# A change to a kernel

A Trainium2 kernel in raw Bass. Each change is traced through the code before it is run; then its result is given, and at the end why.

## The inputs

From the reference program:

~~~python
D_MODEL = 1024
BATCH = 1
SEQ = 256
DEPTH = 2
MIX_WIDTH = D_MODEL
DN_HEAD_DIM = 128
DN_WIDTH = D_MODEL // 2
DN_HEADS = DN_WIDTH // DN_HEAD_DIM
SB_HEAD_DIM = 64
SB_WIDTH = MIX_WIDTH - DN_WIDTH
SB_HEADS = SB_WIDTH // SB_HEAD_DIM
CONV_K = 4
CHUNK = 64
SB_BLOCK = 128
D_FF = 2816
N_EXPERTS = 8
TOP_K = 2
D_FF_EXPERT = 3584
N_DENSE = (DEPTH + 1) // 2
N_MOE = DEPTH // 2
EPS = 1e-6
IN_SPLITS = (DN_WIDTH, DN_WIDTH, DN_WIDTH, DN_WIDTH, DN_HEADS, DN_HEADS, SB_WIDTH, SB_WIDTH, SB_WIDTH)
P_IN = sum(IN_SPLITS)
kernel_name = "hybrid_deltanet_stickbreaking_moe"
_drawn_inputs = setup_inputs
def setup_inputs(seed: int = 0) -> dict:
    key = jax.random.key(seed)
    ks = jax.random.split(key, 19)
    def normal(k, shape, scale):
        return jax.random.normal(k, shape, jnp.float32) * scale
    def gain(k, shape):
        return 1.0 + 0.05 * jax.random.normal(k, shape, jnp.float32)
    x = normal(ks[0], (BATCH, SEQ, D_MODEL), 1.0)
    norm_mix_pre = gain(ks[1], (DEPTH, D_MODEL))
    norm_mix_post = gain(ks[2], (DEPTH, D_MODEL))
    norm_ffn_pre = gain(ks[3], (DEPTH, D_MODEL))
    norm_ffn_post = gain(ks[4], (DEPTH, D_MODEL))
    w_in = normal(ks[5], (DEPTH, D_MODEL, P_IN), D_MODEL ** -0.5)
    conv_w = normal(ks[6], (DEPTH, CONV_K, 3 * DN_WIDTH), CONV_K ** -0.5)
    dn_a_log = jnp.log(jax.random.uniform(ks[7], (DEPTH, DN_HEADS), jnp.float32, 1.0, 16.0))
    dt = jnp.exp(jax.random.uniform(ks[8], (DEPTH, DN_HEADS), jnp.float32, math.log(1e-3), math.log(1e-1)))
    dn_dt_bias = dt + jnp.log(-jnp.expm1(-dt))
    dn_norm_w = gain(ks[9], (DEPTH, DN_HEAD_DIM))
    sb_norm_w = gain(ks[10], (DEPTH, SB_HEAD_DIM))
    w_out = normal(ks[11], (DEPTH, MIX_WIDTH, D_MODEL), MIX_WIDTH ** -0.5)
    ffn_w_gate = normal(ks[12], (N_DENSE, D_MODEL, D_FF), D_MODEL ** -0.5)
    ffn_w_up = normal(ks[13], (N_DENSE, D_MODEL, D_FF), D_MODEL ** -0.5)
    ffn_w_down = normal(ks[14], (N_DENSE, D_FF, D_MODEL), D_FF ** -0.5)
    router_w = normal(ks[15], (N_MOE, D_MODEL, N_EXPERTS), D_MODEL ** -0.5)
    moe_w_gate = normal(ks[16], (N_MOE, N_EXPERTS, D_MODEL, D_FF_EXPERT), D_MODEL ** -0.5)
    moe_w_up = normal(ks[17], (N_MOE, N_EXPERTS, D_MODEL, D_FF_EXPERT), D_MODEL ** -0.5)
    moe_w_down = normal(ks[18], (N_MOE, N_EXPERTS, D_FF_EXPERT, D_MODEL), D_FF_EXPERT ** -0.5)
    return {"x": x, "norm_mix_pre": norm_mix_pre, "norm_mix_post": norm_mix_post,
            "norm_ffn_pre": norm_ffn_pre, "norm_ffn_post": norm_ffn_post, "w_in": w_in,
            "conv_w": conv_w, "dn_a_log": dn_a_log, "dn_dt_bias": dn_dt_bias, "dn_norm_w": dn_norm_w,
            "sb_norm_w": sb_norm_w, "w_out": w_out, "ffn_w_gate": ffn_w_gate, "ffn_w_up": ffn_w_up,
            "ffn_w_down": ffn_w_down, "router_w": router_w, "moe_w_gate": moe_w_gate,
            "moe_w_up": moe_w_up, "moe_w_down": moe_w_down}
def setup_inputs(seed=0):
    import zlib
    import numpy as np
    out = dict(_drawn_inputs(seed))
    spreads = {}
    factors = {}
    for name, (base, spread) in spreads.items():
        noise = np.random.default_rng([zlib.crc32(name.encode()), seed]).standard_normal(out[name].shape)
        drawn = base * np.exp(spread * noise) if base else spread * noise
        out[name] = __import__('jax').numpy.asarray(drawn.astype(out[name].dtype))
    for name, factor in factors.items():
        out[name] = (out[name] * factor).astype(out[name].dtype)
    return out
~~~

## The kernel

This version passes the check below. Parts that the changes do not touch are left out, as marked.

~~~python
from contextlib import ExitStack
import numpy as np
import concourse.bass as bass
from concourse import mybir
F32 = mybir.dt.float32
BF16 = mybir.dt.bfloat16
I32 = mybir.dt.int32
ALU = mybir.AluOpType
ACT = mybir.ActivationFunctionType
AX_X = mybir.AxisListType.X
P = 128
D = 1024
KD = D // P
T = 256
TT = T // P
DEPTH = 2
DN_H, DN_D = 4, 128
DN_W = DN_H * DN_D
SB_H, SB_D = 8, 64
NPR = TT * DN_H
D_FF = 2816
N_EXP = 8
FF_E = 3584
EPS = 1e-6
SLOTS = 88
ROUND_LIMITS = (SLOTS, 2 * SLOTS)
# ... lines 27 to 34 left out
MOE_AT = tuple(sum(MOE_TILES[:c]) for c in range(MOE_CH))
# ... lines 36 to 47 left out
UNIT = 2048
N_OWN = NSLOT * SLOT // UNIT
N_UNIT = N_OWN + 4
# ... lines 51 to 62 left out
UNITS = {u: n for n, u in enumerate(unit_queue())}
LAST_UNIT = {}
for _u, _n in UNITS.items():
    LAST_UNIT[_u[:3]] = _n
# ... lines 67 to 73 stand in the diff
C_TRI = C_UINC + P
C_SB = C_TRI + P
C_LVL = C_SB + 3 * P
C_IOTA = C_LVL + LEVELS * P
C_W8 = C_IOTA + SLOTS
# ... lines 79 to 81 left out
CONV_ROWS = DEPTH * CONV_K * CONV_T
# ... lines 83 to 99 left out
def build(nc, x_in, consts, norm_mix_pre, norm_mix_post, norm_ffn_pre, norm_ffn_post, w_in, conv_w,
          dn_a_log, dn_dt_bias, dn_norm_w, sb_norm_w, w_out, ffn_gate, ffn_up, ffn_down, router_w,
          moe_gate, moe_up, moe_down, out):
    with ExitStack() as ctx:
        def sb(name, cols, dt=F32):
            return ctx.enter_context(nc.sbuf_tensor(name, [P, cols], dt))
        def sem(name):
            return ctx.enter_context(nc.semaphore(name))
        ps = ctx.enter_context(nc.psum_tensor("ps", [P, 8, 512], F32))
        def bank(b, n=1):
            return ps[:, b:b + n, :].rearrange("p b c -> p (b c)")
# ... lines 111 to 118 left out
        late = sb("late", (N_UNIT - N_OWN) * UNIT + 512)
# ... lines 120 to 128 left out
        DR_sb = sb("DR_sb", NPR * P)
        LT_sb = sb("LT_sb", NPR * P)
        AT_sb = sb("AT_sb", NPR * P)
        X_sb = sb("X_sb", NPR * P)
        XT_sb = sb("XT_sb", NPR * P)
# ... lines 134 to 137 left out
        sbe = sb("sbe", 3 * P)
# ... lines 139 to 141 left out
        rounds_i = sb("rounds_i", 1, I32)
        def v3(t, a, lo=0, n=None):
            n = n or t.shape[1] - lo
            return t[:, lo:lo + n].rearrange("p (a b) -> p a b", a=a)
        ident = cst[:, C_ID:C_ID + P]
# ... lines 147 to 149 left out
        ustrict = cst[:, C_SB:C_SB + P]
        ones = cst[:, C_SB + P:C_SB + 2 * P]
        iota = cst[:, C_IOTA:C_IOTA + SLOTS]
        w8 = cst[:, C_W8:C_W8 + N_EXP]
        xv = v3(x_sb, TT)
        hv = v3(h_sb, TT)
        hT = v3(hT_sb, KD)
        mixT = hT
        def wT(h):
            return (wT01, DR_sb, wT45, wpost)[h // 2][:, h % 2 * 3 * P:(h % 2 + 1) * 3 * P]
        qk = qk_sb[:, :].rearrange("p (h k t) -> p h k t", h=DN_H, k=2)
        vT = v3(X_sb, DN_H)
        bv = v3(bv_sb, NPR)
        kend = v3(kend_sb, DN_H)
        sq_v, sk_v = v3(sbq, 4), v3(sbk, 4)
        DR, LT, AT, X, XT = (v3(t, NPR) for t in (DR_sb, LT_sb, AT_sb, X_sb, XT_sb))
        DF = XT
        diag_g, diag_b = LT, AT
        BT = v3(BM, NPR, 0, NPR * P)
        M1 = v3(BM, NPR, NPR * P, NPR * P // 2)
        squares = v3(BM, 8)
        Vn = v3(Vn_sb, NPR)
        S = v3(SR, DN_H, 0, DN_H * P)
        RH1 = v3(SR, DN_H, DN_H * P, DN_H * P)
        zm = v3(sbz, 2)
# ... lines 175 to 182 stand in the diff
        def cols(n):
            at[0] += n
            return small[:, at[0] - n:at[0]]
        ssx, rsx, ssum = cols(2 * TT), cols(TT), cols(TT)
        mhalf = cols(16)
        negA = cols(2 * DN_H)
        nsum, rn = cols(16), cols(16)
        ba = cols(16)
        aa, sabs, sln, spl, g_log = cols(8), cols(8), cols(8), cols(8), cols(8)
        eb, beta = cols(8), cols(8)
        gsum = cols(16)
        gdiff, egl, kcoef = cols(4), cols(4), cols(4)
# ... lines 195 to 204 stand in the diff
        ffn_sg = v3(AT_sb, 4)
        moe_y = h_sb
        moe_yv = v3(h_sb, TT)
        xgT = [v3(wpost, KD, 0, KD * SLOTS), v3(AT_sb, KD, TT * SLOTS, KD * SLOTS)]
# ... lines 209 to 215 stand in the diff
        y_tok = BM[0:SLOTS, D:2 * D]
        yT = v3(hT_sb, KD, 0, KD * SLOTS)
        ring_landed = [sem(f"ring_landed{i}") for i in range(NSLOT)]
        ring_used = sem("ring_used")
        unit_landed = [sem(f"unit_landed{i}") for i in range(N_UNIT)]
        unit_used = sem("unit_used")
        x_landed = [sem(f"x_landed{t}") for t in range(TT)]
        consts_landed, rows_landed, heads_landed, router_landed = (
            sem(n) for n in ("consts_landed", "rows_landed", "heads_landed", "router_landed"))
        wpost_landed, wpostf_landed, out_landed = (sem(n) for n in ("wpost_landed", "wpostf_landed", "out_landed"))
        params_ps, params_ready, half_ready, expA, negA_ready = (
            sem(n) for n in ("params_ps", "params_ready", "half_ready", "expA", "negA_ready"))
        ss_ready, rstd_mean, rstd_ready, h_dve, h_act = (
            sem(n) for n in ("ss_ready", "rstd_mean", "rstd_ready", "h_dve", "h_act"))
        hT_ps, hT_dve, hT_act = (sem(n) for n in ("hT_ps", "hT_dve", "hT_act"))
        proj_done, conv_base, conv_taps, conv_silu, qk_squares, z_gate, ba_copied, sb_copied = (
            sem(n) for n in ("proj_done", "conv_base", "conv_taps", "conv_silu", "qk_squares", "z_gate",
                             "ba_copied", "sb_copied"))
        norms_ps, norms_sum, norms_ready, v_ps, kT_ps = (
            sem(n) for n in ("norms_ps", "norms_sum", "norms_ready", "v_ps", "kT_ps"))
        gate_in, gate_exp, gates_ready, gcum_ps, gcum_ready, gexp_ready, coef_ready, bv_ready, kend_ready = (
            sem(n) for n in ("gate_in", "gate_exp", "gates_ready", "gcum_ps", "gcum_ready", "gexp_ready",
                             "coef_ready", "bv_ready", "kend_ready"))
        diag_ready, bc_ps, decay_in, decay_exp, decay_ready, betadecay_ready, kk_ps, LT_ready, AT_ready = (
            sem(n) for n in ("diag_ready", "bc_ps", "decay_in", "decay_exp", "decay_ready",
                             "betadecay_ready", "kk_ps", "LT_ready", "AT_ready"))
        BT_ready, M1_ps, M1_ready, XM_ps, XTM_ps, X_ready, XT_ready = (
            sem(n) for n in ("BT_ready", "M1_ps", "M1_ready", "XM_ps", "XTM_ps", "X_ready", "XT_ready"))
        vnew_ps, vnew_ready, state_ps, state_ready, ks_ps, rhs1_ready, dno_ps = (
            sem(n) for n in ("vnew_ps", "vnew_ready", "state_ps", "state_ready", "ks_ps", "rhs1_ready", "dno_ps"))
        dn_out, dn_rstd_in, dn_rstd, mixed_dn = (sem(n) for n in ("dn_out", "dn_rstd_in", "dn_rstd", "mixed_dn"))
        sbz_ps, sbz_ready, sb_soft, sb_softplus, sb_keep, sbc_ps, sb_expo, sb_weight, sb_wmask, sbo_ps = (
            sem(n) for n in ("sbz_ps", "sbz_ready", "sb_soft", "sb_softplus", "sb_keep", "sbc_ps", "sb_expo",
                             "sb_weight", "sb_wmask", "sbo_ps"))
        sb_sq, sb_ss, sb_rstd_in, sb_rstd, mixed_sb = (
            sem(n) for n in ("sb_sq", "sb_ss", "sb_rstd_in", "sb_rstd", "mixed_sb"))
# ... lines 252 to 270 stand in the diff
            return ap.unsqueeze(1).broadcast_to([ap.shape[0], n, ap.shape[1]])
        def slot_of(n):
            return ring[:, (n % NSLOT) * SLOT:(n % NSLOT + 1) * SLOT]
# ... lines 274 to 281 left out
        def unit_of(n):
# ... lines 283 to 287 left out
            if i < 10:
                return late[:, (i - 6) * UNIT:(i - 5) * UNIT]
# ... lines 290 to 302 left out
        def per_round(r, n, a_round):
            return r * a_round + n
# ... lines 305 to 322 left out
        def half(h):
            return slice(h * 512, (h + 1) * 512)
# ... lines 325 to 332 left out
        def _(sp_):
# ... lines 334 to 345 left out
            def load_rows(n, ranges, src):
                free_slot(n)
                dst = in_cols(n, sum(b - a for a, b in ranges))
                src = src.rearrange("(k p) c -> p k c", p=P)
# ... lines 350 to 390 left out
            def moe_loads(r, first):
                for (kind, e, c, j), n in UNITS.items():
# ... lines 393 to 396 left out
                    if kind == "d":
                        lo = (MOE_AT[c] + 2 * j) * P
                        dst = down_unit(n)
                        src = moe_down[0, e][lo:lo + 2 * P, :].rearrange("(i p) d -> p i d", p=P)
                    else:
                        f = slice(MOE_AT[c] * P, (MOE_AT[c] + MOE_TILES[c]) * P)
                        ks = gate_ks(c, j)
                        dst = gate_unit(n, c)
                        src = (moe_gate if kind == "g" else moe_up)[0, e][ks.start * P:ks.stop * P, f]\
# ... lines 406 to 409 left out
            rounds = sp_.value_load(rounds_i[0:1, 0:1], min_val=1, max_val=3)
# ... lines 411 to 418 left out
        def _(pe):
            mm = nc.tensor.matmul
# ... lines 421 to 485 left out
            def sb_cumsum(L, h):
# ... lines 487 to 489 left out
                mm(o[:, P:2 * P], ones, sp[:, h % 2, 2 * P:3 * P], start=False, stop=True,
                   skip_group_check=True).then_inc(sbc_ps, 1)
# ... lines 492 to 696 left out
            def dense_ffn():
                n_mt = D_FF // P
                def gate_up(mt, tiles=None, parts=(0, 1)):
                    c, i = FIRST_FFN + mt // 2, mt % 2
                    chunk_landed(pe, c)
                    g, u, _ = gate_up_down(c)
                    if mt >= 4:
                        pe.wait_ge(hid_ready, mt - 3)
                    for which in parts:
                        w = (g, u)[which]
                        for t in (None,) if tiles is None else tiles:
                            lo, hi = (0, T) if t is None else (t * P, (t + 1) * P)
# ... lines 709 to 726 left out
                def last_downs():
                    for t in range(TT):
                        for mt in range(n_mt - 4, n_mt):
# ... lines 730 to 732 left out
                            for half in range(2):
                                if t == 1 and mt == n_mt - 1 and half == 1:
                                    transpose_h(2, 0)
                                ins = mm(bank(4 + 2 * t + half), ffn_hid[:, mt % 4, t * P:(t + 1) * P],
                                         d[:, mt % 2, half * 512:(half + 1) * 512],
# ... lines 738 to 754 left out
            rw = v3(routw, KD)
            for t in range(TT):
                if t:
# ... lines 758 to 788 stand in the diff
                pe.wait_ge(xg_ready, per_round(r, 2 * (e + 1), 2 * N_EXP))
                for t in range(TT):
                    ins = mm(bank(6)[0:SLOTS, t * P:(t + 1) * P], onehot[e % 2][:, t, :], ident_bf, start=True, stop=True)
                ins.then_inc(ohT_ps, 1)
            def landed(r, n):
                pe.wait_ge(unit_landed[n % N_UNIT], per_round(r, 16 * (n // N_UNIT + 1), 16 * ROUND_UNITS // N_UNIT))
            def m_in(r, kind, e, c):
                q = MOE_CH * e + c
                if kind == "g" and c == 0:
                    pe.wait_ge(xg_ready, per_round(r, 2 * (e + 1), 2 * N_EXP))
                if q:
                    pe.wait_ge(msg_ready if kind == "g" else mhid_ready, per_round(r, q, N_CHUNK))
                b = 0 if kind == "g" else 2
                for j in range(MOE_TILES[c] // 2):
# ... lines 803 to 805 left out
                    for i, k in enumerate(gate_ks(c, j)):
                        for m in range(MOE_TILES[c]):
                            o = bank(b + m // 4)[:, m % 4 * SLOTS:(m % 4 + 1) * SLOTS]
                            for lo in (0, P // 2):
                                ins = mm(o[lo:lo + P // 2, :], w[:, i, m * P + lo:m * P + lo + P // 2],
                                         xgT[e % 2][:, k, :], start=(k == 0 and m % 4 == 0), stop=(k == KD - 1),
                                         skip_group_check=True)
                    ins.then_inc(unit_used, 1)
            def m_down(r, e, c):
# ... lines 815 to 818 left out
                for j in range(MOE_TILES[c] // 2):
# ... lines 820 to 822 left out
                    for i in range(2):
                        first, last = c == 0 and j == 0 and i == 0, c == MOE_CH - 1 and j == MOE_TILES[c] // 2 - 1 and i == 1
                        for m in range(KD):
                            o = bank(4 + m // 4)[:, m % 4 * SLOTS:(m % 4 + 1) * SLOTS]
                            for lo in (0, P // 2):
                                ins = mm(o[lo:lo + P // 2, :], d[:, i, m * P + lo:m * P + lo + P // 2],
                                         moe_hid[:, 2 * j + i, :], start=(first and m % 4 == 0), stop=last,
                                         skip_group_check=True)
                    ins.then_inc(unit_used, 1)
            def y_transposes(r, e):
                pe.wait_ge(yT_act, per_round(r, e + 1, N_EXP))
                pe.wait_ge(yT_dve, per_round(r, e + 1, N_EXP))
                if e < N_EXP - 1:
                    pe.wait_ge(ohT_ready, per_round(r, e + 2, N_EXP))
                for m in range(KD):
                    ins = nc.tensor.transpose(bank(6 + m // 4)[0:SLOTS, m % 4 * P:(m % 4 + 1) * P], yT[:, m, :], ident)
                ins.then_inc(yT_ps, 1)
            def scatter(r, e, t):
                if t == 0:
                    pe.wait_ge(ohT_ready, per_round(r, e + 1, N_EXP))
                    pe.wait_ge(y_act, per_round(r, e + 1, N_EXP))
                    pe.wait_ge(y_dve, per_round(r, e + 1, N_EXP))
                elif e < N_EXP - 1:
                    pe.wait_ge(moe_acc[0], per_round(r, e + 1, N_EXP))
                for half in range(2):
# ... lines 848 to 857 stand in the diff
                        m_down(r, e - 1, MOE_CH - 1)
                    else:
                        onehot_transposes(r, 0)
# ... lines 861 to 871 left out
                    if e < N_EXP - 1:
                        gather(r, e + 1)
# ... lines 874 to 880 left out
                m_down(r, N_EXP - 1, MOE_CH - 1)
                y_transposes(r, N_EXP - 1)
                for t in range(TT):
# ... lines 884 to 889 stand in the diff
            nc.scalar.preload_act_table_set("natural_log_exp_and_others")
            act.dma_start(cst[:, 0:P], consts[:, 0:P]).then_inc(ident_landed, 16)
# ... lines 892 to 895 left out
            def pre_squares(u, t):
                for hf in range(2):
                    if u == 0:
# ... lines 899 to 905 stand in the diff
                A(hv[:, t, half(1)], xv[:, t, half(1)], ACT.Copy, scale=rsx[:, t:t + 1]).then_inc(h_act, 1)
            def hT_tiles(u, row, t):
# ... lines 908 to 910 left out
                for k in range(4, KD):
                    A(hT[:, k, t * P:(t + 1) * P], bank(2 * t + 1)[:, (k - 4) * P:(k - 3) * P], ACT.Copy,
                      scale=prm[:, CONV_ROWS + row + k:CONV_ROWS + row + k + 1]).then_inc(hT_act, 1)
            def post_squares(u, wait, src, t):
                wait(act, t)
# ... lines 916 to 929 stand in the diff
                return (qk[:, m, 1, :] if m < 4 else qk[:, m - 4, 0, :] if m < 8 else vT[:, m - 8, :])
            def mixer(L):
                if L == 0:
# ... lines 933 to 937 left out
                    A(negA, headp[:, 0:2 * DN_H], ACT.Exp).then_inc(expA, 1)
# ... lines 939 to 942 left out
                A(sabs, aa, ACT.Abs).then_inc(gate_exp, 1)
                A(eb, ba.rearrange("p (t c) -> p t c", t=TT)[:, :, 0:4], ACT.Exp, scale=-1.0).then_inc(gate_exp, 1)
                act.wait_ge(gate_exp, 4 * L + 1)
                A(sln, sabs, ACT.Exp, scale=-1.0).then_inc(gate_exp, 1)
                act.wait_ge(gate_exp, 4 * L + 3)
                A(sabs, sln, ACT.Ln, bias=1.0).then_inc(gate_exp, 1)
                def conv_first(m):
                    act.wait_ge(*step_sem(L, m + 1))
                    w3 = L * CONV_K * CONV_T + 3 * CONV_T + m
                    A(conv_dst(m), bank(step_bank(m + 1))[:, 0:T], ACT.Copy, scale=prm[:, w3:w3 + 1])\
# ... lines 953 to 976 left out
                def sb_copy(n):
                    kind, i = STEPS[n][0], STEPS[n][1]
                    act.wait_ge(*step_sem(L, n))
                    if kind == "sv":
                        dst, src = hv[:, i, DN_W:D], bank(step_bank(n))
                    else:
                        dst, src = (sq_v if kind == "sq" else sk_v)[:, i, :], bank(step_bank(n))[:, 0:T]
# ... lines 984 to 1023 left out
                A(Vn[:, 4:8, :], bank(0).rearrange("p (a b) -> p a b", a=4), ACT.Copy).then_inc(vnew_ready, 1)
                for t in range(TT):
                    act.wait_ge(sbo_ps, 2 * L + t + 1)
                    A((sbz, sbp)[t][:, 0:512], bank(6 + t), ACT.Square).then_inc(sb_sq, 1)
                for n, k, t, b in ((1, 4, 0, 4), (2, 4, 1, 6), (4, 0, 1, 3)):
                    act.wait_ge(mixT_ps, 4 * L + n)
                    col = CONV_ROWS + (R_SB if k else R_DN) + L
                    A(mixT[:, k:k + 4, t * P:(t + 1) * P], bank(b).rearrange("p (a b) -> p a b", a=4), ACT.Copy,
                      scale=prm[:, col:col + 1]).then_inc(mixT_act, 1)
# ... lines 1033 to 1035 left out
            def dense_ffn():
                for mt in range(D_FF // P):
                    act.wait_ge(gu_ps, mt + 1)
                    if mt >= 4:
                        act.wait_ge(hid_ready, mt - 3)
                    A(ffn_sg[:, mt % 4, :], bank(mt % 4)[:, 0:T], ACT.Silu).then_inc(sg_ready, 1)
                post_then_pre(1, ffn_through, R_MIX + KD)
# ... lines 1043 to 1062 stand in the diff
                act.wait_ge(ohT_ps, per_round(r, e + 1, N_EXP))
                A(onehotT[e % 2], bank(6)[0:SLOTS, 0:T], ACT.Copy).then_inc(ohT_ready, 1)
            def yT_copy(r, e):
                act.wait_ge(unit_used, per_round(r, LAST_UNIT["d", e, MOE_CH - 1] + 1, ROUND_UNITS))
                A(yT[:, 0:4, :], bank(4)[:, 0:4 * SLOTS].rearrange("p (a b) -> p a b", a=4), ACT.Copy).then_inc(yT_act, 1)
            def y_copy(r, e):
                act.wait_ge(yT_ps, per_round(r, e + 1, N_EXP))
                A(y_tok[:, 0:512], bank(6)[0:SLOTS, :], ACT.Copy).then_inc(y_act, 1)
            def m_silu(r, e, c):
                q = MOE_CH * e + c
                act.wait_ge(unit_used, per_round(r, LAST_UNIT["g", e, c] + 1, ROUND_UNITS))
                if q:
                    act.wait_ge(mhid_ready, per_round(r, q, N_CHUNK))
                A(by_bank(moe_sg, c), tiles_of(0, c), ACT.Silu).then_inc(msg_ready, 1)
            with act.Fori(0, rounds) as r:
# ... lines 1078 to 1091 left out
            for t in range(TT):
                post_squares(3, lambda eng, t: eng.wait_ge(moe_acc[t], rounds * N_EXP),
                             lambda t, hf: moe_yv[:, t, half(hf)], t)
        @block.vector
        def _(dve):
            V = nc.vector
            def normalise(u, t):
                dve.wait_ge(rstd_ready, TT * u + t + 1)
                V.tensor_scalar(hv[:, t, half(0)], xv[:, t, half(0)], rsx[:, t:t + 1], None, ALU.mult)\
                    .then_inc(h_dve, 1)
            def hT_tiles(u, row, t):
                dve.wait_ge(hT_ps, 2 * (TT * u + t) + 1)
                V.tensor_tensor(hT[:, 0:4, t * P:(t + 1) * P], bank(2 * t).rearrange("p (a b) -> p a b", a=4),
                                bcl(prm[:, CONV_ROWS + row:CONV_ROWS + row + 4], P), ALU.mult).then_inc(hT_dve, 1)
            def post_weight(u, through, source, w, t):
                through(dve, t)
# ... lines 1108 to 1120 stand in the diff
                    post_weight(u, through, bank_half, w, t)
                    residual(u, t)
                    normalise(u + 1, t)
                    hT_tiles(u + 1, row, t)
            def bank_half(t, hf):
                return bank(4 + 2 * t + hf)
# ... lines 1127 to 1340 left out
            def step(*independent):
                for ins in independent:
                    n[0] += 1
                    ins.then_inc(route_step, 1)
# ... lines 1345 to 1393 stand in the diff
                    V.tensor_tensor(xgT[e % 2][:, 4 * b:4 * b + 4, :],
                                    bank(6 + b)[:, 0:4 * SLOTS].rearrange("p (a b) -> p a b", a=4),
                                    bcl(wffn[:, 4 * b:4 * b + 4], SLOTS), ALU.mult).then_inc(xg_ready, 1)
            def yT_copy(r, e):
                dve.wait_ge(unit_used, per_round(r, LAST_UNIT["d", e, MOE_CH - 1] + 1, ROUND_UNITS))
                V.tensor_copy(yT[:, 4:8, :], bank(5)[:, 0:4 * SLOTS].rearrange("p (a b) -> p a b", a=4)).then_inc(yT_dve, 1)
            def y_copy(r, e):
# ... lines 1401 to 1413 stand in the diff
            def m_hidden(r, e, c):
                q = MOE_CH * e + c
                dve.wait_ge(unit_used, per_round(r, LAST_UNIT["u", e, c] + 1, ROUND_UNITS))
# ... lines 1417 to 1423 stand in the diff
                        yT_copy(r, e - 1)
                    m_hidden(r, e, 0)
# ... lines 1426 to 1433 stand in the diff
                    m_hidden(r, e, 2)
                    m_hidden(r, e, 3)
# ... lines 1436 to 1443 stand in the diff
                residual(3, t)
        @block.gpsimd
        def _(pool):
            G = nc.gpsimd
# ... lines 1448 to 1451 left out
            G.memset(mhalf, -0.5).then_inc(half_ready, 1)
            pool.wait_ge(half_ready, 1)
            def rsqrt(dst, src, scale, mid, done, n_mid):
                G.tensor_scalar(src, src, scale, EPS, ALU.mult, ALU.add).then_inc(mid, 1)
                pool.wait_ge(mid, n_mid)
                G.tensor_tensor(dst, src, mhalf[:, 0:src.shape[1]], ALU.pow).then_inc(done, 1)
            def row_rstd(n, t, parts, mid, done):
                pool.wait_ge(parts, 2 * n - 1)
                G.tensor_scalar(ssum[:, t:t + 1], ssx[:, 2 * t:2 * t + 1], EPS, None, ALU.add).then_inc(mid, 1)
                pool.wait_ge(parts, 2 * n)
                pool.wait_ge(mid, 2 * n - 1)
                G.tensor_tensor(ssum[:, t:t + 1], ssum[:, t:t + 1], ssx[:, 2 * t + 1:2 * t + 2], ALU.add)\
                    .then_inc(mid, 1)
                pool.wait_ge(mid, 2 * n)
                G.tensor_tensor(rsx[:, t:t + 1], ssum[:, t:t + 1], mhalf[:, 0:1], ALU.pow).then_inc(done, 1)
            def pre_rstd(u, t):
                row_rstd(TT * u + t + 1, t, ss_ready, rstd_mean, rstd_ready)
            def post_rstd_of(u, t):
                row_rstd(TT * u + t + 1, t, post_ss, post_mean, post_rstd)
            def post_then_pre(u):
# ... lines 1472 to 1477 stand in the diff
                        pre_rstd(0, t)
                    pool.dma_start(v3(routw, KD), router_w[0].rearrange("(k p) e -> p k e", p=P))\
                        .then_inc(router_landed, 16)
                pool.wait_ge(gcum_ready, L + 1)
                G.tensor_tensor(diag_g, bcm(ident, NPR), bcl(gsum[:, 0:8], P), ALU.mult).then_inc(diag_ready, 1)
                pool.wait_ge(decay_exp, L + 1)
                G.tensor_tensor(DR, DR, bcm(uinc, NPR), ALU.mult).then_inc(decay_ready, 1)
                for m in range(8):
                    pool.wait_ge(conv_silu, CONV_T * L + m + 1)
                    src = qk[:, m, 1, :] if m < 4 else qk[:, m - 4, 0, :]
                    if m == 0:
                        pool.wait_ge(params_ps, 1)
                    G.tensor_tensor(squares[:, m, :], src, src, ALU.mult).then_inc(qk_squares, 1)
                pool.wait_ge(norms_sum, L + 1)
                G.tensor_tensor(rn, nsum, mhalf, ALU.pow).then_inc(norms_ready, 1)
                pool.wait_ge(gates_ready, 5 * (L + 1))
                G.tensor_tensor(diag_b, bcm(ident, NPR), bcl(br, P), ALU.mult).then_inc(diag_ready, 1)
                pool.wait_ge(decay_ready, 2 * L + 1)
                pool.wait_ge(norms_ready, L + 1)
                G.tensor_tensor(DR, DR, bcl(rk, P), ALU.mult).then_inc(decay_ready, 1)
# ... lines 1498 to 1531 left out
                pool.dma_start(wpost[:, :], norm_mix_post[L].partition_broadcast(P)).then_inc(wpost_landed, 16)
                pool.wait_ge(dn_rstd_in, 3 * L + 1)
                G.tensor_scalar(dss, dss, 1.0 / DN_D, EPS, ALU.mult, ALU.add).then_inc(dn_rstd, 1)
# ... lines 1535 to 1555 stand in the diff
_INS = ["x", "norm_mix_pre", "norm_mix_post", "norm_ffn_pre", "norm_ffn_post", "w_in", "conv_w", "dn_a_log",
        "dn_dt_bias", "dn_norm_w", "sb_norm_w", "w_out", "ffn_w_gate", "ffn_w_up", "ffn_w_down", "router_w",
        "moe_w_gate", "moe_w_up", "moe_w_down"]
def constants():
# ... lines 1560 to 1570 left out
    c[:, C_IOTA:C_IOTA + SLOTS] = np.arange(SLOTS)
# ... lines 1572 to 1588 left out
~~~

## The check

Each version is built for the chip and then run in the instruction-level simulator with its race detector on. The run must end, and the outputs must be finite and agree with the reference within bounds. A version can fail by a data race, a semaphore race, a deadlock, NaN or inf, wrong values, a read of memory that it has not written, or a refusal by the build. The simulator fills memory that was never written with NaN and refuses most reads of bytes that still belong to an earlier tile.

## Change 1, to the kernel above

~~~diff
--- before.py
+++ after.py
@@ -67,7 +67,8 @@
 ROUND_UNITS = len(UNITS)
 assert ROUND_UNITS % N_UNIT == 0
 N_STEPS = 25
-ROUTE_GD = 15
+ROUTE_GD = 8
+RANK_UP = 1000.0
 LEVELS = 7
 C_ID = 0
 C_UINC = C_ID + P
@@ -175,8 +176,9 @@
         sp = v3(sbp, 2)
         dn_o = v3(LT_sb, TT)
         dn_sq = v3(AT_sb, TT)
-        post_tmp = (DR_sb, LT_sb)
-        act_junk = (XT_sb[:, :], X_sb[:, :])
+        late4 = v3(late, 4, 0, 4 * D)
+        post_tmp = ((DR_sb, LT_sb),) * 3 + ((late4[:, 0, :], late4[:, 1, :]),)
+        act_junk = ((XT_sb[:, :], X_sb[:, :]),) * 3 + ((late4[:, 2, :], late4[:, 3, :]),)
         rows = BM
         wpost_ffn = sbq[:, :]
         at = [0]
@@ -195,10 +197,10 @@
         eg, scoef, coefq, br = cols(8), cols(4), cols(8), cols(8)
         dss, drs = cols(8), cols(8)
         sss, srs = cols(16), cols(16)
-        lg, sel1, sel2, lg2, cand, sel, gate, rank = (cols(16) for _ in range(8))
-        m1, m2, mx, ge, gd, g1, g2 = (cols(2) for _ in range(7))
+        cand1, sel1, sel2, top, cand2, gate, rank = (cols(16) for _ in range(7))
+        small_bf = cols(8).bitcast(BF16)
+        mx1, mx2, ge, gd, g1, g2 = (cols(2) for _ in range(6))
         cmax, cgt, ctwo = cols(1), cols(1), cols(1)
-        cur_rank, cur_gate = cols(2 * TT), cols(2 * TT)
         assert at[0] <= 416
         rk, rq = rn[:, 0:8], rn[:, 8:16]
         ffn_hid = v3(LT_sb, 4)
@@ -209,7 +211,8 @@
         onehot = [v3(AT_sb[:, :].bitcast(BF16), TT, j * TT * SLOTS, TT * SLOTS) for j in range(2)]
         h_part = [v3(b[:, :].bitcast(BF16), TT) for b in (DR_sb, SR, XT_sb)]
         h_rest = v3(BM, TT)
-        ident_bf = sbe[:, 0:P // 2].bitcast(BF16)
+        ident_bf, ustrict_bf, ones_bf = (sbe[:, i * P // 2:(i + 1) * P // 2].bitcast(BF16) for i in range(3))
+        sel_bf = small_bf[:, 0:16]
         onehotT = [X_sb[0:SLOTS, j * T:(j + 1) * T] for j in range(2)]
         moe_sg = v3(BM, 8, 0, 8 * SLOTS)
         moe_hid = v3(LT_sb, 8, 0, 8 * SLOTS)
@@ -252,19 +255,22 @@
         mixT_ps, mixT_dve, mixT_act = (sem(n) for n in ("mixT_ps", "mixT_dve", "mixT_act"))
         out_t0, ffn_t0, ident_landed = (sem(n) for n in ("out_t0", "ffn_t0", "ident_landed"))
         ba_landed, q01_landed = (sem(n) for n in ("ba_landed", "q01_landed"))
-        part_ready, rest_ready, ident_ready = (sem(n) for n in ("part_ready", "rest_ready", "ident_ready"))
+        part_ready, rest_ready, ident_ready, iota_ready = (
+            sem(n) for n in ("part_ready", "rest_ready", "ident_ready", "iota_ready"))
         post_ss, post_mean, post_rstd, post_w, x_ready = (
             sem(n) for n in ("post_ss", "post_mean", "post_rstd", "post_w", "x_ready"))
         gu_ps, sg_ready, hid_ready, down_done = (sem(n) for n in ("gu_ps", "sg_ready", "hid_ready", "down_done"))
         router_ps, route_step, route_exp, sel_ready, rank_ps, rounds_ready, moe_zero = (
             sem(n) for n in ("router_ps", "route_step", "route_exp", "sel_ready", "rank_ps", "rounds_ready",
                              "moe_zero"))
-        cur_ready, onehot_ready, gather_ps, xg_ready, ohT_ps, ohT_ready = (
-            sem(n) for n in ("cur_ready", "onehot_ready", "gather_ps", "xg_ready", "ohT_ps", "ohT_ready"))
+        onehot_ready, gather_ps, xg_ready, ohT_ps, ohT_ready = (
+            sem(n) for n in ("onehot_ready", "gather_ps", "xg_ready", "ohT_ps", "ohT_ready"))
         msg_ready, mhid_ready, y_act, y_dve, scatter_ps = (
             sem(n) for n in ("msg_ready", "mhid_ready", "y_act", "y_dve", "scatter_ps"))
         yT_act, yT_dve, yT_ps = (sem(n) for n in ("yT_act", "yT_dve", "yT_ps"))
         moe_acc = [sem(f"moe_acc{t}") for t in range(TT)]
+        REST_AT = {(0, 1): 1, (0, 2): 2, (1, 1): 3, (1, 2): 4}
+        PART_AT = {(0, 0): 1, (0, 1): 2, (1, 0): 3, (0, 2): 4, (1, 1): 5, (1, 2): 6}
         def bcl(ap, n):
             return ap.unsqueeze(2).broadcast_to([ap.shape[0], ap.shape[1], n])
         def bcm(ap, n):
@@ -758,31 +764,45 @@
                     transpose_h(3, 1)
                 for k in range(KD):
                     hT_wait(3, t, k)
-                    ins = mm(bank(4)[:, t * 8:(t + 1) * 8], hT[:, k, t * P:(t + 1) * P], rw[:, k, :],
-                             start=(k == 0), stop=(k == KD - 1))
+                    for lo in (0, P // 2):
+                        ins = mm(bank(4)[lo:lo + P // 2, t * 8:(t + 1) * 8],
+                                 hT[:, k, t * P + lo:t * P + lo + P // 2], rw[:, k, :],
+                                 start=(k == 0), stop=(k == KD - 1), skip_group_check=True)
             ins.then_inc(router_ps, 1)
-            pe.wait_ge(sel_ready, 1)
+            pe.wait_ge(ident_ready, 3)
+            pe.wait_ge(sel_ready, TT)
             r5 = bank(5)
-            mm(r5[:, 0:8], ustrict, sel[:, 0:8], start=True, stop=True)
-            mm(r5[:, 8:16], ustrict, sel[:, 8:16], start=True, stop=False)
-            mm(r5[:, 8:16], ones, sel[:, 0:8], start=False, stop=True)
-            mm(r5[:, 16:24], ones, sel[:, 0:8], start=True, stop=False)
-            mm(r5[:, 16:24], ones, sel[:, 8:16], start=False, stop=True).then_inc(rank_ps, 1)
-            pe.wait_ge(rounds_ready, 1)
-            rounds = pe.value_load(rounds_i[0:1, 0:1], min_val=1, max_val=3)
+            mm(r5[:, 0:8], ustrict_bf, sel_bf[:, 0:8], start=True, stop=True)
+            mm(r5[:, 8:16], ustrict_bf, sel_bf[:, 8:16], start=True, stop=False)
+            mm(r5[:, 8:16], ones_bf, sel_bf[:, 0:8], start=False, stop=True)
+            mm(r5[:, 16:24], ones_bf, sel_bf[:, 0:8], start=True, stop=False)
+            mm(r5[:, 16:24], ones_bf, sel_bf[:, 8:16], start=False, stop=True).then_inc(rank_ps, 1)
+            def gather_part(j, k, t, n, start, stop):
+                return mm(bank(6 + k // 4)[:, (k % 4) * SLOTS:(k % 4 + 1) * SLOTS],
+                          h_part[n][:, t, k * P:(k + 1) * P], onehot[j][:, t, :],
+                          start=start, stop=stop, skip_group_check=True)
+            def first_gather():
+                pe.wait_ge(onehot_ready, TT)
+                for t, n in ((0, 0), (0, 1), (0, 2), (1, 0), (1, 1)):
+                    pe.wait_ge(part_ready, PART_AT[t, n])
+                    for k in range(KD):
+                        gather_part(0, k, t, n, t == 0 and n == 0 and k % 4 == 0, False)
+                for b in range(2):
+                    pe.wait_ge(part_ready, PART_AT[1, 2] + b)
+                    for k in range(4 * b, 4 * b + 4):
+                        ins = gather_part(0, k, 1, 2, False, True)
+                    ins.then_inc(gather_ps, 1)
             def gather(r, e):
                 j = e % 2
                 pe.wait_ge(onehot_ready, per_round(r, TT * (e + 1), TT * N_EXP))
-                if e >= 2:
+                if 2 <= e < N_EXP:
                     pe.wait_ge(moe_acc[1], per_round(r, e - 1, N_EXP))
                 elif e == 1:
                     pe.wait_ge(ohT_ready, per_round(r, 1, N_EXP))
                 for k in range(KD):
                     for t in range(TT):
-                        for n, part in enumerate(h_part):
-                            ins = mm(bank(6 + k // 4)[:, (k % 4) * SLOTS:(k % 4 + 1) * SLOTS],
-                                     part[:, t, k * P:(k + 1) * P], onehot[j][:, t, :],
-                                     start=(t == 0 and n == 0), stop=(t == 1 and n == 2))
+                        for n in range(3):
+                            ins = gather_part(j, k, t, n, t == 0 and n == 0, t == 1 and n == 2)
                     if k % 4 == 3:
                         ins.then_inc(gather_ps, 1)
             def onehot_transposes(r, e):
@@ -848,10 +868,10 @@
                     ins = mm(bank(scatter_bank(e, t) + half), onehotT[e % 2][:, t * P:(t + 1) * P],
                              y_tok[:, half * 512:(half + 1) * 512], start=True, stop=True)
                 ins.then_inc(scatter_ps, 1)
-            pe.wait_ge(part_ready, 3 * TT)
-            pe.wait_ge(ident_ready, 1)
+            first_gather()
+            pe.wait_ge(rounds_ready, 1)
+            rounds = pe.value_load(rounds_i[0:1, 0:1], min_val=1, max_val=3)
             with pe.Fori(0, rounds) as r:
-                gather(r, 0)
                 for e in range(N_EXP):
                     m_in(r, "g", e, 0)
                     if e:
@@ -884,6 +904,7 @@
                     scatter(r, N_EXP - 1, t)
                 for t in range(TT):
                     pe.wait_ge(moe_acc[t], per_round(r, N_EXP, N_EXP))
+                gather(r, N_EXP)
         @block.scalar
         def _(act):
             A = nc.scalar.activation
@@ -899,7 +920,7 @@
                         act.wait_ge(x_landed[t], 16)
                     else:
                         act.wait_ge(x_ready, 2 * (TT * (u - 1) + t) + hf + 1)
-                    A(act_junk[t][:, half(hf)], xv[:, t, half(hf)], ACT.Square, scale=D ** -0.5,
+                    A(act_junk[u][t][:, half(hf)], xv[:, t, half(hf)], ACT.Square, scale=D ** -0.5,
                       accum_out=ssx[:, 2 * t + hf:2 * t + hf + 1]).then_inc(ss_ready, 1)
             def normalise(u, t):
                 act.wait_ge(rstd_ready, TT * u + t + 1)
@@ -916,14 +937,28 @@
                 for hf in range(2):
                     if hf and u < 3:
                         act.wait_ge(post_w, 2 * (TT * u + t) + 1)
-                    A(act_junk[t][:, half(hf)], src(t, hf), ACT.Square, scale=D ** -0.5,
+                    A(act_junk[u][t][:, half(hf)], src(t, hf), ACT.Square, scale=D ** -0.5,
                       accum_out=ssx[:, 2 * t + hf:2 * t + hf + 1]).then_inc(post_ss, 1)
             def post_then_pre(u, wait, row):
                 for t in range(TT):
                     post_squares(u, wait, bank_half, t)
+                    if u == 2 and t:
+                        split(0, 1)
                     pre_squares(u + 1, t)
                     normalise(u + 1, t)
+                    if u == 2:
+                        split(t, 0)
                     hT_tiles(u + 1, row, t)
+            def split(t, n):
+                if n:
+                    act.wait_ge(rest_ready, REST_AT[t, n])
+                else:
+                    act.wait_ge(h_dve, TT * 3 + t + 1)
+                    act.wait_ge(h_act, TT * 3 + t + 1)
+                A(h_part[n][:, t, :], h_rest[:, t, :] if n else hv[:, t, :], ACT.Copy).then_inc(part_ready, 1)
+            def last_split(hf):
+                act.wait_ge(rest_ready, REST_AT[1, 2] + hf)
+                A(h_part[2][:, 1, half(hf)], h_rest[:, 1, half(hf)], ACT.Copy).then_inc(part_ready, 1)
             def bank_half(t, hf):
                 return bank(4 + 2 * t + hf)
             def conv_dst(m):
@@ -1043,20 +1078,12 @@
             mixer(0)
             dense_ffn()
             mixer(1)
-            def split(n, t):
-                if n:
-                    act.wait_ge(rest_ready, TT * (n - 1) + t + 1)
-                else:
-                    act.wait_ge(h_dve, TT * 3 + t + 1)
-                    act.wait_ge(h_act, TT * 3 + t + 1)
-                A(h_part[n][:, t, :], h_rest[:, t, :] if n else hv[:, t, :], ACT.Copy).then_inc(part_ready, 1)
-            for n in range(2):
-                for t in range(TT):
-                    split(n, t)
+            split(0, 2)
+            split(1, 1)
             act.wait_ge(route_step, ROUTE_GD)
             A(ge, gd, ACT.Exp).then_inc(route_exp, 1)
-            for t in range(TT):
-                split(2, t)
+            for hf in range(2):
+                last_split(hf)
             act.wait_ge(rounds_ready, 1)
             rounds = act.value_load(rounds_i[0:1, 0:1], min_val=1, max_val=3)
             def onehotT_copy(r, e):
@@ -1108,13 +1135,13 @@
                 for n, hf in enumerate((1, 0)):
                     if n and u < 3:
                         dve.wait_ge(post_ss, 2 * (TT * u + t) + 1)
-                    V.tensor_tensor(post_tmp[t][:, half(hf)], source(t, hf), w[:, half(hf)], ALU.mult)\
+                    V.tensor_tensor(post_tmp[u][t][:, half(hf)], source(t, hf), w[:, half(hf)], ALU.mult)\
                         .then_inc(post_w, 1)
             def residual(u, t):
                 dve.wait_ge(post_rstd, TT * u + t + 1)
                 dve.wait_ge(post_w, 2 * (TT * u + t + 1))
                 for hf in range(2):
-                    V.scalar_tensor_tensor(xv[:, t, half(hf)], post_tmp[t][:, half(hf)], rsx[:, t:t + 1],
+                    V.scalar_tensor_tensor(xv[:, t, half(hf)], post_tmp[u][t][:, half(hf)], rsx[:, t:t + 1],
                                            xv[:, t, half(hf)], ALU.mult, ALU.add).then_inc(x_ready, 1)
             def post_then_pre(u, through, w, row):
                 for t in range(TT):
@@ -1345,49 +1372,51 @@
                 dve.wait_ge(route_step, n[0])
             def tv(ap):
                 return ap.rearrange("p (t e) -> p t e", t=TT)
-            def first_max(src, best, chosen):
-                step(V.tensor_reduce(best, tv(src), AX_X, ALU.max))
-                step(V.tensor_tensor(tv(cand), tv(src), bcl(best, N_EXP), ALU.is_equal))
-                step(V.tensor_tensor(tv(cand), tv(cand), bcm(w8, TT), ALU.mult))
-                step(V.tensor_reduce(mx, tv(cand), AX_X, ALU.max))
-                step(V.tensor_tensor(tv(chosen), tv(cand), bcl(mx, N_EXP), ALU.is_equal))
+            def of(ap, t):
+                return ap[:, t * N_EXP:(t + 1) * N_EXP]
+            lgp = bank(4)[:, 0:2 * N_EXP]
             dve.wait_ge(router_ps, 1)
-            step(V.tensor_copy(lg, bank(4)[:, 0:16]))
-            step(V.tensor_reduce(m1, tv(lg), AX_X, ALU.max))
-            first_max(lg, m1, sel1)
-            step(V.scalar_tensor_tensor(lg2, sel1, -3.0e38, lg, ALU.mult, ALU.add))
-            step(V.tensor_reduce(m2, tv(lg2), AX_X, ALU.max))
-            first_max(lg2, m2, sel2)
-            V.tensor_tensor(sel, sel1, sel2, ALU.add).then_inc(sel_ready, 1)
-            step(V.tensor_tensor(gd, m2, m1, ALU.subtract))
+            step(*(V.max(of(top, t), of(lgp, t)) for t in range(TT)))
+            step(*(V.scalar_tensor_tensor(of(c, t), of(lgp, t), top[:, t * N_EXP + i:t * N_EXP + i + 1], w8,
+                                          ALU.is_equal, ALU.mult)
+                   for i, c in enumerate((cand1, cand2)) for t in range(TT)))
+            step(V.tensor_reduce(mx1, tv(cand1), AX_X, ALU.max),
+                 V.tensor_tensor(gd, top.rearrange("p (t e) -> p t e", t=TT)[:, :, 1:2].rearrange("p t e -> p (t e)"),
+                                 top.rearrange("p (t e) -> p t e", t=TT)[:, :, 0:1].rearrange("p t e -> p (t e)"),
+                                 ALU.subtract))
             assert n[0] == ROUTE_GD
-            dve.wait_ge(sel_ready, 1)
+            step(*(V.scalar_tensor_tensor(of(cand2, t), of(cand1, t), mx1[:, t:t + 1], of(cand2, t),
+                                          ALU.is_lt, ALU.mult) for t in range(TT)),
+                 *(V.tensor_scalar(of(sel1, t), of(cand1, t), mx1[:, t:t + 1], None, ALU.is_equal) for t in range(TT)))
+            step(V.tensor_reduce(mx2, tv(cand2), AX_X, ALU.max))
+            for t in range(TT):
+                V.scalar_tensor_tensor(of(sel_bf, t), of(cand2, t), mx2[:, t:t + 1], of(sel1, t),
+                                       ALU.is_equal, ALU.add).then_inc(sel_ready, 1)
+            dve.wait_ge(sel_ready, TT)
+            dve.wait_ge(rank_ps, 1)
+            step(V.scalar_tensor_tensor(rank, bank(5)[:, 0:16], RANK_UP, sel_bf, ALU.add, ALU.mult))
+            def hot(e):
+                j = e % 2
+                for t in range(TT):
+                    V.tensor_scalar(onehot[j][:, t, :], iota, rank[:, t * N_EXP + e:t * N_EXP + e + 1], None,
+                                    ALU.is_equal).then_inc(onehot_ready, 1)
+            dve.wait_ge(iota_ready, 1)
+            hot(0)
+            step(V.tensor_reduce(cmax, bank(5)[:, 16:24], AX_X, ALU.max))
+            step(V.tensor_scalar(cgt, cmax, float(ROUND_LIMITS[0]), None, ALU.is_gt),
+                 V.tensor_scalar(ctwo, cmax, float(ROUND_LIMITS[1]), 1.0, ALU.is_gt, ALU.add))
+            V.tensor_tensor(rounds_i[:, :], cgt, ctwo, ALU.add).then_inc(rounds_ready, 1)
+            dve.wait_ge(rounds_ready, 1)
+            rounds = dve.value_load(rounds_i[0:1, 0:1], min_val=1, max_val=3)
             dve.wait_ge(route_exp, 1)
             step(V.tensor_scalar(g1, ge, 1.0, None, ALU.add))
-            step(V.reciprocal(g1, g1))
+            step(V.reciprocal(g1, g1),
+                 *(V.tensor_scalar(of(sel2, t), of(cand2, t), mx2[:, t:t + 1], None, ALU.is_equal) for t in range(TT)))
             step(V.tensor_tensor(g2, g1, ge, ALU.mult))
             step(V.tensor_tensor(tv(sel1), tv(sel1), bcl(g1, N_EXP), ALU.mult),
                  V.tensor_tensor(tv(sel2), tv(sel2), bcl(g2, N_EXP), ALU.mult))
             step(V.tensor_tensor(gate, sel1, sel2, ALU.add))
-            dve.wait_ge(rank_ps, 1)
-            step(V.tensor_reduce(cmax, bank(5)[:, 16:24], AX_X, ALU.max),
-                 V.scalar_tensor_tensor(rank, bank(5)[:, 0:16], 1000.0, sel, ALU.add, ALU.mult))
-            step(V.tensor_scalar(cgt, cmax, float(ROUND_LIMITS[0]), None, ALU.is_gt),
-                 V.tensor_scalar(ctwo, cmax, float(ROUND_LIMITS[1]), 1.0, ALU.is_gt, ALU.add),
-                 V.tensor_scalar(rank, rank, -1000.0, None, ALU.add))
-            V.tensor_tensor(rounds_i[:, :], cgt, ctwo, ALU.add).then_inc(rounds_ready, 1)
-            dve.wait_ge(rounds_ready, 1)
-            rounds = dve.value_load(rounds_i[0:1, 0:1], min_val=1, max_val=3)
             wffn = prm[:, CONV_ROWS + R_FFN + KD:CONV_ROWS + R_FFN + 2 * KD]
-            def choose(r, e):
-                j = e % 2
-                cr, cg = cur_rank[:, j * TT:(j + 1) * TT], cur_gate[:, j * TT:(j + 1) * TT]
-                V.tensor_copy(cr, tv(rank)[:, :, e:e + 1].rearrange("p t e -> p (t e)")).then_inc(cur_ready, 1)
-                V.tensor_copy(cg, tv(gate)[:, :, e:e + 1].rearrange("p t e -> p (t e)")).then_inc(cur_ready, 1)
-                dve.wait_ge(cur_ready, per_round(r, 2 * (e + 1), 2 * N_EXP))
-                for t in range(TT):
-                    V.tensor_scalar(onehot[j][:, t, :], iota, cr[:, t:t + 1], None, ALU.is_equal)\
-                        .then_inc(onehot_ready, 1)
             def gathered(r, e):
                 for b in range(2):
                     dve.wait_ge(gather_ps, per_round(r, 2 * e + b + 1, 2 * N_EXP))
@@ -1401,13 +1430,12 @@
                 dve.wait_ge(yT_ps, per_round(r, e + 1, N_EXP))
                 V.tensor_copy(y_tok[:, 512:D], bank(7)[0:SLOTS, :]).then_inc(y_dve, 1)
             def accumulate(r, e):
-                j = e % 2
                 if e == 0:
                     dve.wait_ge(moe_zero, 1)
                 for t in range(TT):
                     dve.wait_ge(scatter_ps, per_round(r, TT * e + t + 1, TT * N_EXP))
                     V.scalar_tensor_tensor(moe_yv[:, t, :], bank(scatter_bank(e, t), 2),
-                                           cur_gate[:, j * TT + t:j * TT + t + 1], moe_yv[:, t, :],
+                                           gate[:, t * N_EXP + e:t * N_EXP + e + 1], moe_yv[:, t, :],
                                            ALU.mult, ALU.add).then_inc(moe_acc[t], 1)
                 for t in range(TT):
                     dve.wait_ge(moe_acc[t], per_round(r, e + 1, N_EXP))
@@ -1417,7 +1445,6 @@
                 dve.wait_ge(msg_ready, per_round(r, q + 1, N_CHUNK))
                 V.tensor_tensor(by_bank(moe_hid, c), by_bank(moe_sg, c), tiles_of(2, c), ALU.mult).then_inc(mhid_ready, 1)
             with dve.Fori(0, rounds) as r:
-                choose(r, 0)
                 gathered(r, 0)
                 for e in range(N_EXP):
                     if e:
@@ -1426,8 +1453,10 @@
                     if e:
                         y_copy(r, e - 1)
                         accumulate(r, e - 1)
-                    if e < N_EXP - 1:
-                        choose(r, e + 1)
+                    if e == N_EXP - 1:
+                        V.tensor_scalar(rank, rank, -float(SLOTS), None, ALU.add).then_inc(route_step, 1)
+                        dve.wait_ge(route_step, r + (n[0] + 1))
+                    hot((e + 1) % N_EXP)
                     m_hidden(r, e, 1)
                     if e < N_EXP - 1:
                         gathered(r, e + 1)
@@ -1436,8 +1465,6 @@
                 yT_copy(r, N_EXP - 1)
                 y_copy(r, N_EXP - 1)
                 accumulate(r, N_EXP - 1)
-                V.tensor_scalar(rank, rank, -float(SLOTS), None, ALU.add).then_inc(route_step, 1)
-                dve.wait_ge(route_step, r + (n[0] + 1))
             dve.wait_ge(wpostf_landed, 32)
             for t in range(TT):
                 post_weight(3, lambda eng, t: None, lambda t, hf: moe_yv[:, t, half(hf)], wpost_ffn, t)
@@ -1472,6 +1499,19 @@
                 for t in range(TT):
                     post_rstd_of(u, t)
                     pre_rstd(u + 1, t)
+                    if u == 2 and t == 0:
+                        rest(0, 1)
+            def rest(t, n):
+                pool.wait_ge(part_ready, PART_AT[t, n - 1])
+                if n > 1:
+                    pool.wait_ge(rest_ready, REST_AT[t, n - 1])
+                G.tensor_tensor(h_rest[:, t, :], h_rest[:, t, :] if n > 1 else hv[:, t, :], h_part[n - 1][:, t, :],
+                                ALU.subtract).then_inc(rest_ready, 1)
+            def last_rest(hf):
+                pool.wait_ge(part_ready, PART_AT[1, 1])
+                pool.wait_ge(rest_ready, REST_AT[1, 1])
+                G.tensor_tensor(h_rest[:, 1, half(hf)], h_rest[:, 1, half(hf)], h_part[1][:, 1, half(hf)],
+                                ALU.subtract).then_inc(rest_ready, 1)
             def mixer(L):
                 if L == 0:
                     for t in range(TT):
@@ -1535,21 +1575,23 @@
                 pool.wait_ge(dn_rstd, 2 * L + 1)
                 G.tensor_tensor(drs, dss, mhalf[:, 0:8], ALU.pow).then_inc(dn_rstd, 1)
                 pool.wait_ge(sbz_ps, SB_H * (L + 1))
+                if L == 1:
+                    for dst, src in ((ident_bf, ident), (ustrict_bf, ustrict), (ones_bf, ones)):
+                        G.tensor_copy(dst, src).then_inc(ident_ready, 1)
+                    G.tensor_scalar(iota, iota, RANK_UP, None, ALU.add).then_inc(iota_ready, 1)
                 pool.dma_start(wpost_ffn, norm_ffn_post[L].partition_broadcast(P)).then_inc(wpostf_landed, 16)
                 post_then_pre(2 * L)
             mixer(0)
             post_then_pre(1)
             mixer(1)
-            G.tensor_copy(ident_bf, ident).then_inc(ident_ready, 1)
-            for n in range(2):
-                for t in range(TT):
-                    pool.wait_ge(part_ready, TT * n + t + 1)
-                    if n:
-                        pool.wait_ge(rest_ready, t + 1)
-                    G.tensor_tensor(h_rest[:, t, :], h_rest[:, t, :] if n else hv[:, t, :], h_part[n][:, t, :],
-                                    ALU.subtract).then_inc(rest_ready, 1)
+            pool.wait_ge(h_dve, TT * 4)
+            rest(0, 2)
+            rest(1, 1)
+            pool.wait_ge(sel_ready, TT)
+            for hf in range(2):
+                last_rest(hf)
             pool.wait_ge(hT_ps, 2 * TT * 4)
-            pool.wait_ge(rest_ready, 2 * TT)
+            pool.wait_ge(rest_ready, REST_AT[1, 2] + 1)
             G.memset(moe_y[:, :], 0.0).then_inc(moe_zero, 1)
             for t in range(TT):
                 post_rstd_of(3, t)
~~~

### Trace

1. Hunks in order.
   - Constants: `ROUTE_GD = 8`, `RANK_UP = 1000.0`.
   - `post_tmp` and `act_junk` are indexed by `u`. Entry 3 lies in `late`, columns 0..4095.
   - Small columns are renamed, and `cur_rank`/`cur_gate` go.
   - `ustrict_bf` and `ones_bf` join `ident_bf` in `sbe`; `sel_bf` is new.
   - Semaphores: `iota_ready` is added, `cur_ready` removed, and `REST_AT`/`PART_AT` hold counts.
   - PE: router matmuls in halves (bank 4), bf16 rank matmuls (bank 5), `first_gather` before the loop (banks 6, 7), and `gather(r, N_EXP)` at the end of a round.
   - ACT: junk by `u`, splits interleaved into `post_then_pre(2)`.
   - DVE: routing through `V.max`, one-hots straight from `rank`, `hot` for the next round at e = 7.
   - Pool: `rest` interleaved, bf16 constants and the raised iota written inside `mixer(1)`.

2. Does the routing count match? The `V.max` step adds 2, the candidates 4, and `mx1` with `gd` 2. The total is 8, so the assert holds. Each `V.max` reads 8 PSUM values and writes 8 columns of `top`. Each candidate operation has one PSUM input plus `w8` in SBUF, which is legal.

3. Is the choice of two experts right? Without a tie, `cand1` holds the weight of the best expert and 0 elsewhere. At the second expert `cand1 < mx1` holds, so `cand2` keeps its weight. With a tie both arrays hold the same weights, and `is_lt` drops the one chosen first. `sel_bf` receives 0 or 1, exact in bf16. The small tile gives up more columns than it gains.

4. Ranks: a chosen token has 1000 + rank, an unchosen one 0, and iota runs 1000..1087. After one subtraction of 88 the unchosen value is -88, and the second block of ranks falls on 1000..1087. No false match arises. `hot(0)` follows the wait on `iota_ready`.

5. Loop counts. `hot(0)` gives `onehot_ready` 2 before the loop, then each round adds 16. `gather(0, 1)` waits for 4, `gather(0, 7)` for 16, and `gather(0, 8)` for 18 = 2 + 16. `gather_ps` stands at 2 after `first_gather`, 16 after `gather(0, 7)` and 18 after `gather(0, 8)`, and `gathered(1, 0)` waits for 17 and 18. The rank decrement comes after `hot(7)` was issued in trip e = 6, and its wait is `r + (n[0] + 1)`, one increment per round. These counts agree.

6. Parts. ACT issues (0,0), (0,1), (1,0), (0,2), (1,1), then two halves, so `part_ready` is 1..7, as `PART_AT` says. Pool issues (0,1), (0,2), (1,1), then two halves, so `rest_ready` is 1..5. Is there a cycle? `rest(0, 1)` waits for part 1, which needs `h_dve` and `h_act` at 7, both behind `pre_rstd(3, 0)`, already issued. `split(0, 1)` waits for rest 1. No cycle is found.

7. PSUM flags in `first_gather`: `start` is true only for k = 0 and k = 4 at t = 0, n = 0, once per bank. The Trainium skill's PSUM page says `first_mm` clears the bits of the whole bank over the quadrants written, and later writes onto clear bits overwrite. So k = 1..3 overwrite first and then add. In the loop form each k closes before the next start. The router halves lie in separate quadrants, and t = 1 starts after t = 0 is complete. Values hold. The final gather waits for both `moe_acc` counts, so banks 6 and 7 have been read.

8. `sbe` is now written in `mixer(1)` after `sbz_ps` reaches 16. Could head 7 still use `sbe`? `sbz_ps` alone would not order that. Pool has also waited on `dn_rstd_in`, whose sums need `Vn[:, 4:8, :]`, copied by ACT. That copy is printed late in ACT's mixer, just before the `sbo_ps` squares. If the `sbe` users are the ACT steps before it, the chain closes them. Those lines are left out, so a residual risk remains.

9. Where does entry 3 of the scratch get used? `post_squares(3, ...)` and `post_weight(3, ...)` come after the loop. By then every expert's units have been consumed by PE, as `moe_acc` shows, so `late` is free there. The move is also needed, since the last `gather(r, N_EXP)` still reads `DR_sb`, `SR` and `XT_sb`.

10. There is another user: `pre_squares(u + 1, t)` inside ACT's `post_then_pre(2, ...)`. With u + 1 = 3 it writes `act_junk[3][t]`, that is `late4[:, 2, :]` = columns 2048..3071 for t = 0 and `late4[:, 3, :]` = 3072..4095 for t = 1. Before the change these writes went to `XT_sb` and `X_sb`. They run before routing, hence before the expert loop.

11. Who else writes those columns then? `unit_of` returns `late[:, (i - 6) * UNIT:(i - 5) * UNIT]`, so i = 7 is exactly columns 2048..4095. Unit 7 is among the first weights of expert 0. `moe_loads(r, first)` takes a `first` flag and stands ahead of `rounds = sp_.value_load(...)`, which suggests that first units are prefetched before the round count exists. The call and its waits are left out.

12. Could a left-out wait close this? ACT's square increments only `ss_ready`, printed as waited on by Pool's `row_rstd`. The diff changes nothing in the sync block. An old guard on `late` would have been made for its old users. It would protect the squares only if it happened to follow the pre-norm of layer 1's FFN for both tiles. A guard on projection or out-projection comes earlier: ACT writes after `x_ready`, which follows the out-projection. `x_ready` says nothing about the unit's DMA. The DMA into unit 7 and the two squares would then be unordered, and a landed weight would be overwritten with squares before `m_in` reads it.

13. Weighing. Routing, counts, PSUM flags and the next-round gather hold. The early `sbe` write is closed by the likely DeltaNet chain. The fault met first would be ACT's `pre_squares(3, 0)` writing `late` columns 2048..3071 against the prefetch of unit 7. It rests on the left-out position of the first loads, so it is probable, not certain. The race detector should report it before wrong values are compared. The forecast is a data race.

Verdict before the run: it fails with a data race (chance of passing: 42 in 100).

### Result

The version failed with a data race.

~~~text
RaceCondition: Single-core race (core 0)
WRITE(late) without proper synchronization with prior op WRITE(late) that updates unit_landed7 to 16, but this WRITE only waited on unit_landed7 >= 0. The prior op is SDMA packets on HWDGE queue of SP (qSPDynamicHW) engines 0,1,2,3,4,5,6,7,8,9,10,11,12,13,14,15 (#97 on engine 0).
Prior Instruction I-180 :  SP DMACopy out=[dt.float32@late_set+2048:[[8704, 128], [1024, 2], [1, 1024]]] in=[dt.float32@in_moe_w_up_set+2752512:[[3584, 128], [458752, 2], [1, 1024]]] queue=qSPDynamicHW mode=Copy oob_is_err=True cce_op=AluOpType.bypass single_packet=False ant_dge_precooked=True  update:S[unit_landed7]+=16
Current Instruction I-17305 : ACT Activation wait:S[x_ready]>=9 out=[dt.float32@late_set+2048:[[8704, 128], [1, 512]], dt.float32@small_set:[[416, 128], [1, 1]]] in=[dt.float32@x_sb_set:[[2048, 128], [1, 512]], 0, 0.03125, 0] func=ActivationFunctionType.Square  update:S[ss_ready]++1
~~~

## Trying a fix

Steps 10 to 12 found it: I-17305, `x_ready` >= 9, is `pre_squares(3, 0)` writing `late` from column 2048 with no wait on I-180's `unit_landed7`. Pre-norm squares need the old scratch at every `u`; only `post_squares(3, ...)` should use `late`.

~~~diff
--- before.py
+++ after.py
@@ -921,5 +921,5 @@
                     else:
                         act.wait_ge(x_ready, 2 * (TT * (u - 1) + t) + hf + 1)
-                    A(act_junk[u][t][:, half(hf)], xv[:, t, half(hf)], ACT.Square, scale=D ** -0.5,
+                    A(act_junk[0][t][:, half(hf)], xv[:, t, half(hf)], ACT.Square, scale=D ** -0.5,
                       accum_out=ssx[:, 2 * t + hf:2 * t + hf + 1]).then_inc(ss_ready, 1)
             def normalise(u, t):
~~~

Both tiles' pre-norm squares return to `XT_sb` and `X_sb`, so neither meets unit 7. `split(0, 2)` later overwrites `XT_sb`, but its `rest_ready` wait follows Pool's `pre_rstd(3, 0)`, which waited on `ss_ready`; the last squares on `late` follow the `moe_acc` waits. No count or space total changes. The main risk is a hidden second fault, likely around the early `sbe` writes or the first gather, so a pass is favoured but not certain. Chance of passing: 77 in 100.

The patched version passed the check.

The pass confirms that the reported race is gone and no other was found; the patched version was not run on a chip. The patch cures the fault, adds no wait, and gives up only the move of the pre-norm squares into `late`. "only `post_squares(3, ...)` should use `late`" is too narrow: `post_weight(3, ...)` and `residual(3, t)` use entry 3 of `post_tmp` there, after the loop. No hunk was tested alone.

## Why change 1 failed

Before the change the place protected the squares: `XT_sb` and `X_sb` are tensors apart from `late`.

On a chip the early load has likely landed first, so the squares would replace weights that `m_in` multiplies in the first round. A wait on the landing alone would fix that order, not cure it.

The trace in hindsight. The forecast before the run was right. Steps 10 and 11 decided it and hold: they found the second user of entry 3 and matched its columns with unit 7. Steps 11 and 12 rested on left-out lines for the early load and for any guard; the result settles both.

Recounted: `ROUTE_GD` 2 + 4 + 2 = 8, `onehot_ready` 2 + 16 = 18, `gather_ps` 2 + 14 + 2 = 18, parts 1 to 7, rests 1 to 5.

Step 8 left the `sbe` users open, since their lines are left out. The patched version has the same `sbe` writes and passed, but the printed lines alone do not show what orders them.

To carry over. When scratch output is moved into a buffer that also receives prefetched weights, list every call that indexes the new entry (here `pre_squares(u + 1, t)` reaches entry 3 before the loop), and compare its columns and time with the loads and their readers.
